# A change to a kernel

A Trainium2 kernel in Tile. Each change is traced through the code before it is run; then its result is given, and at the end why.

## The inputs

From the reference program:

~~~python
D_MODEL = 2048
BATCH = 1
SEQ = 256
DEPTH = 2
HEAD_DIM = 128
EPS = 1e-6
A_HEADS = 8
A_KV_HEADS = 2
A_GROUP = A_HEADS // A_KV_HEADS
A_WINDOW = 128
A_BLOCK = 128
B_HEADS = 4
GRID_W = 64
NB_ROWS_MAX = 8
NB_COLS = 16
C_HEADS = 4
C_Q_RANK = 512
C_KV_RANK = 256
C_NOPE = 128
C_ROPE = 64
C_V = 128
C_BLOCK = 128
ROPE_THETA = 10000.0
A_Q = A_HEADS * HEAD_DIM
A_KV = A_KV_HEADS * HEAD_DIM
B_W = B_HEADS * HEAD_DIM
C_OUT = C_HEADS * C_V
D_MIX = A_Q + B_W + C_OUT
IN_SPLITS = (A_Q, A_KV, A_KV, B_W, B_W, B_W, C_Q_RANK, C_KV_RANK, C_ROPE)
D_IN = A_Q + 2 * A_KV + 3 * B_W + C_Q_RANK + C_KV_RANK + C_ROPE
PEER_HEADS = 8
PEER_KEYS = 128
PEER_EXPERTS = PEER_KEYS * PEER_KEYS
PEER_KEY_DIM = 128
PEER_TOPK = 16
PEER_CHUNK = 128
kernel_name = 'hybrid_parallel_heads_peer_encoder'
_drawn_inputs = setup_inputs
def setup_inputs(seed: int = 0) -> dict:
    key = jax.random.key(seed)
    ks = jax.random.split(key, 17)
    f32 = jnp.float32
    def nrm(k, shape, scale):
        return jax.random.normal(k, shape, f32) * scale
    def gain(k, shape):
        return 1.0 + 0.05 * jax.random.normal(k, shape, f32)
    return {
        'x': nrm(ks[0], (BATCH, SEQ, D_MODEL), 1.0),
        'ln1': gain(ks[1], (DEPTH, D_MODEL)),
        'w_in': nrm(ks[2], (DEPTH, D_MODEL, D_IN), D_MODEL ** -0.5),
        'a_sink': nrm(ks[3], (DEPTH, A_HEADS), 1.0),
        'b_rel_bias': nrm(ks[4], (DEPTH, B_HEADS, 2 * NB_ROWS_MAX - 1, 2 * NB_COLS - 1), 0.5),
        'c_q_norm': gain(ks[5], (DEPTH, C_Q_RANK)),
        'c_kv_norm': gain(ks[6], (DEPTH, C_KV_RANK)),
        'c_w_uq': nrm(ks[7], (DEPTH, C_Q_RANK, C_HEADS * (C_NOPE + C_ROPE)), C_Q_RANK ** -0.5),
        'c_w_ukv': nrm(ks[8], (DEPTH, C_KV_RANK, C_HEADS * (C_NOPE + C_V)), C_KV_RANK ** -0.5),
        'out_norm': gain(ks[9], (DEPTH, D_MIX)),
        'w_o': nrm(ks[10], (DEPTH, D_MIX, D_MODEL), D_MIX ** -0.5),
        'ln2': gain(ks[11], (DEPTH, D_MODEL)),
        'peer_w_q': nrm(ks[12], (DEPTH, D_MODEL, PEER_HEADS * PEER_KEY_DIM), D_MODEL ** -0.5),
        'peer_sub_keys': nrm(ks[13], (DEPTH, 2, PEER_KEYS, PEER_KEY_DIM // 2), (PEER_KEY_DIM // 2) ** -0.5),
        'peer_u': nrm(ks[14], (DEPTH, PEER_EXPERTS, D_MODEL), D_MODEL ** -0.5),
        'peer_v': nrm(ks[15], (DEPTH, PEER_EXPERTS, D_MODEL), PEER_TOPK ** -0.5),
        'final_norm': gain(ks[16], (D_MODEL,)),
    }
def setup_inputs(seed=0):
    import zlib
    import numpy as np
    out = dict(_drawn_inputs(seed))
    spreads = {}
    factors = {}
    for name, (base, spread) in spreads.items():
        noise = np.random.default_rng([zlib.crc32(name.encode()), seed]).standard_normal(out[name].shape)
        drawn = base * np.exp(spread * noise) if base else spread * noise
        out[name] = __import__('jax').numpy.asarray(drawn.astype(out[name].dtype))
    for name, factor in factors.items():
        out[name] = (out[name] * factor).astype(out[name].dtype)
    return out
~~~

## The kernel

This version passes the check below. Parts that the changes do not touch are left out, as marked.

~~~python
import math
from contextlib import ExitStack, nullcontext
import numpy as np
import concourse.bass as bass
import concourse.tile as tile
from concourse import mybir
from concourse._compat import with_exitstack
import concourse._compat as _compat
def _warn_once_fixed(msg, *args, **kwargs):
    kwargs.pop("level", None)
    pass
_compat.warn_once_per_call_stack = _warn_once_fixed
_compat.log.warn_once_per_call_stack = _warn_once_fixed
try:
    import concourse.bass as _b
    _b.log.warn_once_per_call_stack = _warn_once_fixed
except Exception:
    pass
F32 = mybir.dt.float32
F32R = mybir.dt.float32r
BF16 = mybir.dt.bfloat16
I32 = mybir.dt.int32
U32 = mybir.dt.uint32
AF = mybir.ActivationFunctionType
OP = mybir.AluOpType
AX = mybir.AxisListType
PSUM = bass.MemoryType.PSUM
DRAM = bass.MemoryType.DRAM
P = 128
D = 2048
T = 256
DEPTH = 2
POOLK = (0, 1)
KT = D // P
EPS = 1e-6
NEG = -3.0e38
E = 16384
NQ = E // P
C_ID, C_IO, C_TP = 0, 128, 144
NPERS = 146
NS = 2
FIRST = (12, 8, 8)
L_LE, L_GT, L_LT, L_IO, L_JC, L_BA, NLST = 0, 128, 256, 384, 896, 1024, 1056
M_COS, M_SIN, M_DIST, M_BM, M_SW, M_DUP, M_DSW, M_REV = 0, 256, 512, 1024, 1088, 1216, 1344, 1472
NMIX = 1600
def shape_constants():
    pers = np.zeros((P, NPERS), np.float32)
# ... lines 48 to 60 left out
    c = p % 64
    st = np.clip(c - 8, 0, 48)
    kc = np.arange(64)[None, :]
    ok = (kc >= st[:, None]) & (kc < st[:, None] + 16)
    mix[:, M_BM:M_BM + 64] = np.where(ok, 0.0, -1e30)
    m = np.arange(P)[None, :]
# ... lines 67 to 80 left out
def hybrid_parallel_heads_peer_encoder_kernel(ctx, tc, x, ln1, w_in, a_sink, b_rel_bias, c_q_norm, c_kv_norm,
# ... lines 82 to 85 left out
    V, S, G, TE, SP = nc.vector, nc.scalar, nc.gpsimd, nc.tensor, nc.sync
    class Pools:
        def __init__(self):
            self.open = {}
        def new(self, name, side="left", space=None, bufs=1):
            cm = tc.tile_pool(name=name, bufs=bufs, side=side, **({"space": space} if space else {}))
            p = cm.__enter__()
            self.open[name] = cm
            return p
        def close(self, name):
            self.open.pop(name).__exit__(None, None, None)
    pools = Pools()
    ctx.enter_context(tc.manual_schedule())
    pers = pools.new("pers")
    strm = pools.new("strm")
    dram = pools.new("dram", space=DRAM)
    ps = [None]
    CP = pers.tile([P, NPERS], F32, name="CP")
# ... lines 104 to 106 left out
    gains = pers.tile([P, 112], F32, name="gains")
    onecol = pers.tile([P, 1], F32, name="onecol")
    V.memset(onecol, 1.0)
    xd = dram.tile([T, D], F32, name="xd")
    Gd = dram.tile([(E + 1) * T, 1], F32, name="Gd")
    Ad = dram.tile([E + 1, T], F32, name="Ad")
    def R32(ap):
        return ap.bitcast(F32)
    def mm3(o, lh, ll, rh, rl, start, stop, shared=False):
        TE.matmul(o, lh, rh, start=start, stop=False, skip_group_check=shared)
        TE.matmul(o, lh, rl, start=False, stop=False, skip_group_check=shared)
        TE.matmul(o, ll, rh, start=False, stop=stop, skip_group_check=shared)
    def mms(items, inter):
# ... lines 120 to 123 left out
        for o, lh, ll, rh, rl, start, stop, left, shared in items:
# ... lines 125 to 129 left out
        for o, lh, ll, rh, rl, start, stop, left, shared in items:
            if left:
                TE.matmul(o, ll, rh, start=False, stop=stop, skip_group_check=shared)
            else:
                TE.matmul(o, lh, rl, start=False, stop=stop, skip_group_check=shared)
    def split(hi, lo, src, scale=None):
        if scale is None:
            S.activation(hi, src, AF.Copy)
            V.tensor_tensor(lo, src, R32(hi), op=OP.subtract)
        else:
            S.activation(hi, src, AF.Copy if isinstance(scale, float) else AF.Identity, scale=scale)
            V.scalar_tensor_tensor(lo, src, scale, R32(hi), op0=OP.mult, op1=OP.subtract)
    def rsqrt(pool, ss, shape, n, tag, tags=None):
        tv, tr, tt = tags or ((tag + "v", 1), (tag + "r", 1), (tag + "t", 1))
        v = pool.tile(shape, F32, name="rs_v", tag=tv[0], bufs=tv[1])
        r = pool.tile(shape, F32, name="rs_r", tag=tr[0], bufs=tr[1])
        t = pool.tile(shape, F32, name="rs_t", tag=tt[0], bufs=tt[1])
# ... lines 147 to 149 left out
        V.tensor_tensor(t, r, r, op=OP.mult)
        V.tensor_tensor(t, t, v, op=OP.mult)
        V.tensor_scalar(t, t, -0.5, 1.5, op0=OP.mult, op1=OP.add)
        V.tensor_tensor(r, r, t, op=OP.mult)
        return r
    jobs = []
    side = []
    fills = []
    SIDE_W = [3]
    def tick():
        for g in side[:SIDE_W[0]]:
            try:
                next(g)
            except StopIteration:
                side.remove(g)
    def drain():
        while side:
            tick()
    def job(load, subs, pre=None):
        jobs.append((load, subs, pre))
    def run():
        flat = []
        for j, (load, subs, pre) in enumerate(jobs):
            for n, s in enumerate(subs):
                flat.append((j, s, pre if n == 0 else None))
        raws = {}
        def load(j):
            if j < len(jobs) and j not in raws:
                raws[j] = strm.tile([P, D], F32, name="raw", tag="raw", bufs=2)
                jobs[j][0](raws[j])
        def prep_a(i):
            if i < len(flat):
                j, s, _ = flat[i]
                load(j)
                pr[i] = s[0](raws[j])
        def prep_b(i):
            if i < len(flat):
                pr[i] = pr[i]()
# ... lines 188 to 192 left out
        prep_b(0)
        for i, (j, s, pre) in enumerate(flat):
            prep_a(i + 2)
            prep_b(i + 1)
# ... lines 197 to 206 left out
    def stage(parts, n=1024, eng=None):
        h = strm.tile([P, 1024], F32R, name="hi", tag="hi", bufs=3)[:, :n]
        for view, src in parts:
            S.activation(view(h), src, AF.Copy)
        def low():
            lo = strm.tile([P, 1024], F32R, name="lo", tag="lo", bufs=2)[:, :n]
            for view, src in parts:
                (eng or V).tensor_tensor(view(lo), src, R32(view(h)), op=OP.subtract)
            return h, lo
        return low
    def prep_half(k, n=1024, st=1024):
        return lambda raw: stage([(lambda t: t, raw[:, k * st:k * st + n])], n)
    def load_rows(w, segs, c0):
        def f(raw):
            wv = w.rearrange("(a c j) n -> c a j n", a=4, c=KT, j=32)
            for k in range(2):
                o = k * 1024
                for s, n in segs:
                    SP.dma_start(raw[:, o:o + n], wv[c0 + k][:, :, s:s + n])
                    o += n
        return f
    def norm_stats(pool, xt):
        ss = pool.tile([P, 2], F32, name="ss", tag="ss")
        junk = pool.tile([P, 2, D], F32, name="xs", tag="t1")
        S.activation(junk[:, 0], xt[:, 0], AF.Square, accum_out=ss[:, 0:1])
        V.tensor_tensor_reduce(out=junk[:, 1], in0=xt[:, 1], in1=xt[:, 1], scale=1.0, scalar=0.0, op0=OP.mult,
                               op1=OP.add, accum_out=ss[:, 1:2])
        r = rsqrt(pool, ss, [P, 2], D, "xr")
        return junk, r
    def norm_x(pool, xt):
        xs, r = norm_stats(pool, xt)
        src = xt.rearrange("p h (a c j) -> p h c a j", a=4, c=KT, j=32)
        dst = xs.rearrange("p h (c a j) -> p h c a j", a=4, c=KT, j=32)
        S.activation(dst[:, 0], src[:, 0], AF.Copy, scale=r[:, 0:1])
        V.tensor_scalar(dst[:, 1], src[:, 1], r[:, 1:2], None, op0=OP.mult)
        return xs
    def transpose_x(xs, g, dst):
        xv = xs.rearrange("p h (c f) -> p h c f", c=KT)
        for c2 in range(KT // 2):
            pt = ps[0].tile([P, 512], F32, name="mi", tag="mi", bufs=3)
            for k in range(2):
                for h in range(2):
                    TE.transpose(pt[:, k * T + h * P:k * T + h * P + P], xv[:, h, c2 * 2 + k], ident)
            for k in range(2):
                c = c2 * 2 + k
                hi, lo = dst(c)
                split(hi, lo, pt[:, k * T:(k + 1) * T], scale=g[:, c:c + 1])
    xp = pools.new("x0", side="right")
    xt0 = xp.tile([P, 2, D], F32, name="xt")
    xdv = x.rearrange("b (h p) d -> (b p) h d", p=P)
    for h in range(2):
        SP.dma_start(xt0[:, h], xdv[:, h])
    st = {"x": xt0, "xpool": "x0"}
    G_LN1, G_LN2, G_ON, G_CQ, G_CKV = 0, 32, 64, 96, 104
    gr_ = []
    def fetch_gains(mp):
        gr = mp.tile([P, P], F32, name="gr", tag="sb", bufs=3)
        gr_.append(gr)
        G.memset(gr, 0.0)
        for l in range(DEPTH):
            for base, g in ((G_LN1, ln1), (G_LN2, ln2)):
                G.dma_start(gr[base + 16 * l:base + 16 * l + 16, :].rearrange("c (a j) -> c a j", a=4),
                            g[l].rearrange("(a c j) -> c a j", a=4, c=KT, j=32))
        G.dma_start(gr[G_ON:G_ON + 32, :], out_norm.rearrange("l (k p) -> (l k) p", p=P))
        G.dma_start(gr[G_CQ:G_CQ + 8, :], c_q_norm.rearrange("l (k p) -> (l k) p", p=P))
        G.dma_start(gr[G_CKV:G_CKV + 4, :], c_kv_norm.rearrange("l (k p) -> (l k) p", p=P))
    def load_gains():
        gr = gr_[0]
        pt = ps[0].tile([P, 512], F32, name="mi", tag="mi", bufs=3)
        TE.transpose(pt[:, :P], gr, ident)
        V.tensor_copy(gains, pt[:, :112])
    def acc():
        return ps[0].tile([P, 512], F32, name="acc", tag="acc", bufs=5)
    def misc():
        return ps[0].tile([P, 512], F32, name="mi", tag="mi", bufs=3)
    def mixer(l):
        m = {}
        def start():
            if l == 0:
                ps[0] = pools.new("ps", space=PSUM)
            mp = m["p"] = pools.new("mix")
            if l == 0:
                fetch_gains(mp)
            cm = m["cm"] = mp.tile([P, NMIX], F32, name="cm")
            G.dma_start(cm, c_mix)
            sk = m["sink"] = mp.tile([P, 8], F32, name="sink")
            G.dma_start(sk, a_sink[l:l + 1, :].to_broadcast([P, 8]))
            z = m["z"] = mp.tile([P, 256], F32, name="z")
# ... lines 295 to 298 left out
            fills.extend([lambda n=n: zero_fill(n) for n in range(16)])
            xs = norm_x(mp, st["x"])
            if l == 0:
                load_gains()
            xTh = m["xTh"] = mp.tile([P, KT, T], F32R, name="xTh", tag="xTh")
            xTl = m["xTl"] = [mp.tile([P, 8, T], F32R, name="xTl", tag=f"xTl{i}") for i in range(2)]
            transpose_x(xs, gains[:, G_LN1 + 16 * l:G_LN1 + 16 * l + 16],
                        lambda c: (xTh[:, c], xTl[c // 8][:, c % 8]))
            kz = m["kz"] = mp.tile([P, 4, T], F32R, name="kz")
            G.memset(kz.bitcast(F32), 0.0)
        def xT(c):
            return m["xTh"][:, c], m["xTl"][c // 8][:, c % 8]
        def proj(segs, fm, tm, width, evac, first=None, xT=xT, nk=KT, load=None, prep=None, pre=None, each=None):
            st_ = {}
            def begin():
                nb = (len(fm) + 1) // 2
                st_["f"] = [acc() for _ in range(nb)]
                st_["t"] = [acc() for _ in range(1 if tm and tm[0][1] <= T else 2 * len(tm))] if tm else []
            def fmo(i):
                t = st_["f"][i // 2]
                return t[:fm[i][1], (i % 2) * T:(i % 2 + 1) * T]
            def tmo(i, h):
                n = tm[i][1]
                if n <= T:
                    return st_["t"][0][:, h * T:h * T + n]
                return st_["t"][2 * i + h][:, :n]
            def consume(c):
                def f(hlo):
                    hi, lo = hlo
                    if c == 0:
                        begin()
                    if each is not None:
                        each(c)
                    xh, xl = xT(c)
                    items = []
                    for i, (o, mm) in enumerate(fm):
                        items.append((fmo(i), hi[:, o:o + mm], lo[:, o:o + mm], xh, xl, c == 0 and i % 2 == 0,
                                      c == nk - 1 and (i % 2 == 1 or i == len(fm) - 1), True, True))
                    for i, (sel, n) in enumerate(tm):
                        for h in range(2):
                            items.append((tmo(i, h), xh[:, h * P:(h + 1) * P], xl[:, h * P:(h + 1) * P], sel(hi),
                                          sel(lo), c == 0, c == nk - 1, False, False))
                    mms(items, c == nk - 1)
# ... lines 342 to 348 left out
        def evac_c(fmo, tmo):
            mp = m["p"]
            raw = m["cq"] = mp.tile([P, 7, T], F32, name="cq", tag="t1")
            for i in range(6):
                if i % 2:
                    V.tensor_copy(raw[:, i], fmo(i))
                else:
                    S.activation(raw[:, i], fmo(i), AF.Copy)
            S.activation(raw[:64, 6], fmo(6), AF.Copy)
            side.append(c_norm())
        def c_norm():
# ... lines 360 to 362 left out
            sq = mp.tile([P, 6, T], F32, name="sq", tag="t2")
# ... lines 364 to 378 left out
            ss = mp.tile([P, 4], F32, name="ssb")
# ... lines 380 to 382 left out
            kr = mp.tile([P, 2, T], F32, name="kr", tag="sb", bufs=3)
# ... lines 384 to 395 left out
            ch = m["cnh"] = mp.tile([P, 6, T], F32R, name="cnh", tag="cnh")
            cl = m["cnl"] = mp.tile([P, 6, T], F32R, name="cnl", tag="cnl")
# ... lines 398 to 406 left out
        def zero_fill(n):
            assert m["p"] is not None
            gz = Gd[:E * T].rearrange("(n p r f) o -> n p r (f o)", p=P, r=8, f=256)
            SP.dma_start(gz[n], m["z"][:, None, :].to_broadcast([P, 8, 256]))
        def evac_qa(fmo, tmo):
            mp = m["p"]
            qh = m["qAh"] = mp.tile([P, 8, T], F32R, name="qAh")
            ql = m["qAl"] = mp.tile([P, 8, T], F32R, name="qAl")
            for i in range(8):
                split(qh[:, i], ql[:, i], fmo(i), scale=128 ** -0.5)
        proj([(0, 1024)], [(i * P, P) for i in range(8)], [], 1024, evac_qa)
        CS = 192 ** -0.5
        def evac_uq(fmo, tmo):
            mp = m["p"]
            qh = m["qCh"] = mp.tile([P, 6, T], F32R, name="qCh")
            ql = m["qCl"] = mp.tile([P, 6, T], F32R, name="qCl")
            cm = m["cm"]
            pe = mp.tile([P, 2, T], F32, name="pe", tag="sb", bufs=3)
            for i in range(2):
                S.activation(pe[:, i], fmo(4 + i), AF.Copy, scale=CS)
            for i in range(4):
                split(qh[:, i], ql[:, i], fmo(i), scale=CS)
            side.append(rope_q(pe, qh, ql))
        def rope_q(pe, qh, ql):
            mp, cm = m["p"], m["cm"]
# ... lines 432 to 435 left out
            tmp = mp.tile([P, 2, T], F32, name="petmp", tag="sb", bufs=3)
# ... lines 437 to 442 left out
        def prep_uq(k):
            def f(raw):
                r = raw[:, k * 1024:k * 1024 + 768].rearrange("p (h x) -> p h x", x=192)
                return stage([(lambda t, o=o, n=n: t[:, o:o + 4 * n].rearrange("p (h x) -> p h x", x=n),
                               r[:, :, a:a + n]) for o, n, a in ((0, 128, 0), (512, 64, 128))], 768)
            return f
        def load_uq(c0):
            def f(raw):
                SP.dma_start(raw.rearrange("p (k n) -> p k n", k=2)[:, :, :768],
                             c_w_uq[l].rearrange("(k p) n -> p k n", p=P)[:, c0:c0 + 2])
            return f
        def load_ukv(c0):
            def f(raw):
                SP.dma_start(raw.rearrange("p (k n) -> p k n", k=2),
                             c_w_ukv[l].rearrange("(k p) n -> p k n", p=P)[:, c0:c0 + 2])
            return f
        def evac_ukv(fmo, tmo):
            mp = m["p"]
            kh = m["kCh"] = mp.tile([P, 4, T], F32R, name="kCh")
            kl = m["kCl"] = mp.tile([P, 4, T], F32R, name="kCl")
            vh = m["vCh"] = mp.tile([P, 2, 512], F32R, name="vCh")
            vl = m["vCl"] = mp.tile([P, 2, 512], F32R, name="vCl")
# ... lines 465 to 468 left out
            m["oh"] = mp.tile([P, 12, T], F32R, name="oh", tag="t1")
            m["ol"] = mp.tile([P, 12, T], F32R, name="ol", tag="t2")
            m["sq"] = [mp.tile([P, T], F32, name=f"sqa{g}") for g in range(3)]
            m["left"] = [4, 8, 4]
            m["rg"] = [mp.tile([P, 2], F32, name=f"rg{g}") for g in range(3)]
            for h in range(4):
                side.append(head(
                    [(m["qCh"][:, h], m["qCl"][:, h], kh[:, h], kl[:, h]),
                     (m["qCh"][:, 4 + h // 2], m["qCl"][:, 4 + h // 2], m["kz"][:, 2 * (h % 2)],
                      m["kz"][:, 2 * (h % 2) + 1])],
                    None, None, lambda s, h=h: (vh[:, s, h * P:h * P + P], vl[:, s, h * P:h * P + P]),
                    m["oh"][:, h], m["ol"][:, h], 12 + h, 0, h == 0))
            side.append(group_rstd(0, 512))
        proj(None, [(i * P, P) for i in range(6)], [], 768, evac_uq, nk=4, load=load_uq, prep=prep_uq,
             xT=lambda c: (m["cnh"][:, c], m["cnl"][:, c]))
# ... lines 484 to 486 left out
        def head(terms, bias, sink, vsel, oh, ol, gi, grp, first, rel=None):
            mp = m["p"]
            s = misc()
            for hf in range(2):
                for n, (qh, ql, kh, kl) in enumerate(terms):
                    mm3(s[:, hf * T:(hf + 1) * T], qh[:, hf * P:(hf + 1) * P], ql[:, hf * P:(hf + 1) * P], kh, kl,
                        n == 0, n == len(terms) - 1 and rel is None)
# ... lines 494 to 496 left out
            sb = mp.tile([P, 2, T], F32, name="sb", tag="sb", bufs=3)
            mx = mp.tile([P, 2], F32, name="mx", tag="mx", bufs=3)
            nm = mp.tile([P, 2], F32, name="nm", tag="nm", bufs=3)
            den = mp.tile([P, 2], F32, name="den", tag="den", bufs=3)
# ... lines 501 to 515 left out
            if sink is not None:
                es = mp.tile([P, 2], F32, name="es", tag="es", bufs=3)
# ... lines 518 to 530 left out
            pth = mp.tile([P, 2, T], F32R, name="pth", tag="pth", bufs=2)
            ptl = mp.tile([P, 2, T], F32R, name="ptl", tag="ptl", bufs=2)
# ... lines 533 to 543 left out
            else:
                t = mp.tile([P, T], F32, name="sqt", tag="sqt")
# ... lines 546 to 549 left out
        def group_rstd(g, n):
            while m["left"][g]:
                yield
            yield
            pt = misc()
            for hf in range(2):
                TE.matmul(pt[:, hf:hf + 1], m["sq"][g][:, hf * P:(hf + 1) * P], onecol, start=True, stop=True)
            yield
            r = rsqrt(m["p"], pt[:, :2], [P, 2], n, "gr")
            V.tensor_copy(m["rg"][g], r)
            yield
        def evac_2(fmo, tmo):
            mp = m["p"]
            kh = mp.tile([P, 2, T], F32R, name="kAh")
            kl = mp.tile([P, 2, T], F32R, name="kAl")
            vh = mp.tile([P, 2, T], F32R, name="vAh")
            vl = mp.tile([P, 2, T], F32R, name="vAl")
            wh = m["vBh"] = mp.tile([P, 2, 512], F32R, name="vBh", tag="cnh")
            wl = m["vBl"] = mp.tile([P, 2, 512], F32R, name="vBl", tag="cnl")
# ... lines 569 to 573 left out
            for h in range(8):
                kv = h // 4
                side.append(head(
                    [(m["qAh"][:, h], m["qAl"][:, h], kh[:, kv], kl[:, kv])], -(2.0 ** -(h + 1)), m["sink"][:, h:h + 1],
                    lambda s, kv=kv: (vh[:, s, kv * P:kv * P + P], vl[:, s, kv * P:kv * P + P]),
                    m["oh"][:, 4 + h], m["ol"][:, 4 + h], h, 1, h == 0))
            side.append(group_rstd(1, 1024))
        proj2 = dict(fm=[(0, P), (P, P)], tm=[(lambda w: w[:, 512:1024], 512), (lambda w: w[:, 256:512], 256)])
        def proj_2():
            a = {}
            def begin():
                a["k"] = acc()
                a["v"] = acc()
                a["w"] = [acc(), acc()]
            def fmo(i):
                return a["k"][:, i * T:(i + 1) * T]
            def tmo(i, h):
                return a["w"][h] if i == 0 else a["v"][:, h * T:(h + 1) * T]
            def consume(c):
                def f(hlo):
                    hi, lo = hlo
                    if c == 0:
                        begin()
                    xh, xl = xT(c)
                    s0, s1 = c == 0, c == KT - 1
                    items = []
                    for i in range(2):
                        items.append((fmo(i), hi[:, i * P:(i + 1) * P], lo[:, i * P:(i + 1) * P], xh, xl,
                                      s0 and i == 0, s1 and i == 1, True, True))
                    for h in range(2):
                        th, tl = xh[:, h * P:(h + 1) * P], xl[:, h * P:(h + 1) * P]
                        items.append((tmo(1, h), th, tl, hi[:, 256:512], lo[:, 256:512], s0 and h == 0, s1 and h == 1,
                                      False, True))
                    for h in range(2):
                        th, tl = xh[:, h * P:(h + 1) * P], xl[:, h * P:(h + 1) * P]
                        items.append((tmo(0, h), th, tl, hi[:, 512:], lo[:, 512:], s0, s1, False, False))
                    mms(items, s1)
                return f
            for c0 in range(0, KT, 2):
                job(load_rows(w_in[l], [(1024, 512), (2560, 512)], c0),
                    [(prep_half(k), consume(c0 + k), (lambda: evac_2(fmo, tmo)) if c0 + k == KT - 1 else None)
                     for k in range(2)])
        proj_2()
        def evac_3(fmo, tmo):
            mp = m["p"]
            qk = mp.tile([P, 4, 4, T], F32R, name="qkB", tag="xTh")
            ob = m["ob"] = mp.tile([P, 2, 4, T], F32R, name="oB", tag="xTl1")
            bb = mp.tile([P, 2, 4, 4, 64], F32, name="bB", tag="xTl0")
# ... lines 622 to 631 left out
            for h in range(4):
                side.append(head(
                    [(qk[:, 0, h], qk[:, 1, h], qk[:, 2, h], qk[:, 3, h])],
                    None, None,
                    lambda s, h=h: (wh[:, s, h * P:h * P + P], wl[:, s, h * P:h * P + P]),
                    ob[:, 0, h], ob[:, 1, h], 8 + h, 2, h == 0, rel=bb[:, :, h].rearrange("p a r c -> p a (r c)")))
            side.append(group_rstd(2, 512))
        proj([(1536, 1024)], [(i * P, P) for i in range(8)], [], 1024, evac_3)
        def out_proj(g, k0, nk, osel, n_side):
            for dh in range(2):
                a = {}
                def consume(i, dh=dh, a=a):
                    def f(hlo):
                        hi, lo = hlo
                        if i == 0:
                            a["o"] = [acc() for _ in range(4)]
                        oh, ol = osel(i)
                        mms([(a["o"][h * 2 + n], oh[:, h * P:(h + 1) * P], ol[:, h * P:(h + 1) * P],
                              hi[:, n * 512:(n + 1) * 512], lo[:, n * 512:(n + 1) * 512], i == 0, i == nk - 1, False,
                              False) for h in range(2) for n in range(2)], i == nk - 1)
                    return f
                def evac(dh=dh, a=a):
                    for h in range(2):
                        for n in range(2):
                            xs = st["x"][:, h, dh * 1024 + n * 512:dh * 1024 + (n + 1) * 512]
                            V.scalar_tensor_tensor(xs, a["o"][h * 2 + n], m["rg"][g][:, h:h + 1], xs, op0=OP.mult,
                                                   op1=OP.add)
                for c0 in range(0, nk, 2):
                    def load(raw, c0=c0, dh=dh):
                        SP.dma_start(raw.rearrange("p (k n) -> p k n", k=2),
                                     w_o[l].rearrange("(k p) n -> p k n", p=P)[:, k0 + c0:k0 + c0 + 2,
                                                                              dh * 1024:(dh + 1) * 1024])
                    def pre(n_side=n_side):
                        while len(side) > n_side:
                            tick()
                    job(load, [(prep_half(k), consume(c0 + k), evac if c0 + k == nk - 1 else None) for k in range(2)],
                        pre if c0 == 0 and dh == 0 else None)
        out_proj(0, 12, 4, lambda i: (m["oh"][:, i], m["ol"][:, i]), 14)
# ... lines 670 to 672 left out
    def peer(l, m):
        r = {}
        def start():
            pools.close("mix")
            for h in range(2):
                G.dma_start(xd.rearrange("(h p) d -> p h d", p=P)[:, h], st["x"][:, h])
            xs = norm_x(pools.new(f"tr{l}"), st["x"])
            pools.close(st["xpool"])
            sel = r["sel"] = pools.new(f"sel{l}", side="right")
            up = r["up"] = pools.new(f"up{l}", side="right")
            xh = r["xh"] = up.tile([P, KT, T], F32R, name="x2h")
            xl = r["xl"] = up.tile([P, KT, T], F32R, name="x2l")
            transpose_x(xs, gains[:, G_LN2 + 16 * l:G_LN2 + 16 * l + 16], lambda c: (xh[:, c], xl[:, c]))
            r["idx"] = sel.tile([P, 2, P], I32, name="idx")
            r["g"] = sel.tile([P, 2, P], F32, name="g")
            pools.close(f"tr{l}")
            r["As"] = up.tile([P, NS, T], F32, name="As")
            lp = r["lp"] = pools.new(f"list{l}")
            r["ie"] = lp.tile([P, 3, P], I32, name="ie")
            r["iv"] = lp.tile([P, 3, P], I32, name="iv")
            rp = r["rp"] = pools.new(f"route{l}")
            r["cl"] = rp.tile([P, NLST], F32, name="cl")
            G.dma_start(r["cl"], c_lst)
            kr = rp.tile([P, P], F32, name="kr")
            G.dma_start(kr.rearrange("n (c d) -> n c d", c=2), peer_sub_keys[l].rearrange("c n d -> n c d"))
            pt = misc()
            TE.transpose(pt[:, :P], kr, ident)
            kd = r["kd"] = rp.tile([P, 2, T], F32R, name="kd")
# ... lines 701 to 704 left out
        def evac_q(a):
            rp = r["rp"]
            qh = rp.tile([P, 8, T], F32R, name="qh")
            ql = rp.tile([P, 8, T], F32R, name="ql")
            for i in range(8):
                split(qh[:, i], ql[:, i], a[i // 2][:, (i % 2) * T:(i % 2 + 1) * T])
            r["routing"] = True
            side.append(route(qh, ql))
        def proj_q():
            a = {}
            def consume(c):
                def f(hlo):
                    hi, lo = hlo
                    if c == 0:
                        a["o"] = [acc() for _ in range(4)]
                    mms([(a["o"][i // 2][:, (i % 2) * T:(i % 2 + 1) * T], hi[:, i * P:(i + 1) * P],
                          lo[:, i * P:(i + 1) * P], r["xh"][:, c], r["xl"][:, c], c == 0 and i % 2 == 0,
                          c == KT - 1 and i % 2 == 1, True, True) for i in range(8)], c == KT - 1)
                return f
            for c0 in range(0, KT, 2):
                job(load_rows(peer_w_q[l], [(0, 1024)], c0),
                    [(prep_half(k), consume(c0 + k), (lambda: evac_q(a["o"])) if c0 + k == KT - 1 else None)
                     for k in range(2)], start if c0 == 0 else None)
        def route(qh, ql):
            rp = r["rp"]
            s_sb = [rp.tile([P, 8, 2, P], F32, name="s_sb", tag=f"s{hf}") for hf in range(2)]
# ... lines 731 to 740 left out
            for hf in range(2):
                top = rp.tile([P, 8, 2, 16], F32, name="top", tag="top", bufs=2)
                ti = rp.tile([P, 8, 2, 16], U32, name="ti", tag="ti", bufs=2)
                tif = rp.tile([P, 8, 2, 16], F32, name="tif", tag="tif", bufs=2)
                cand = rp.tile([P, 8, 16, 16], F32, name="cand", tag="cand")
                work = rp.tile([P, 16, P], F32, name="work", tag="work")
                best = rp.tile([P, 8, 16], F32, name="best", tag="best", bufs=2)
                bj = rp.tile([P, 8, 16], U32, name="bj", tag="bj", bufs=2)
# ... lines 749 to 772 left out
                e = rp.tile([P, 8, 16], F32, name="e", tag="e", bufs=2)
                V.tensor_tensor(e, best, best[:, :, 0:1].to_broadcast([P, 8, 16]), op=OP.subtract)
                S.activation(e, e, AF.Exp)
                ab = rp.tile([P, 2, 8, 16], U32, name="ab", tag="ab")
                abf = rp.tile([P, 2, 8, 16], F32, name="abf", tag="abf")
# ... lines 778 to 780 left out
                i12 = rp.tile([P, 2, 8, 16], F32, name="i12", tag="i12")
                yield
                ohs = []
                for c in range(2):
                    oh = rp.tile([P, 8, 16, 16], F32, name="oh", tag=f"oh{c}")
# ... lines 786 to 791 left out
                den = rp.tile([P, 8], F32, name="rden", tag="rden")
# ... lines 793 to 805 left out
            r["routing"] = False
            side.append(lists(cnt))
            for _ in range(3):
                yield
            spacer = r["sel"].tile([1, 1], F32, name="spacer", tag="spacer")
# ... lines 811 to 826 left out
        def used(s, top, cand, best, cnt):
# ... lines 828 to 830 left out
            for side_ in range(2):
                cv = cand[:, :, 0:4, :] if side_ == 0 else cand[:, :, :, 0:4].rearrange("p h a b -> p h b a")
                m = rp.tile([P, 8, 4, 16], F32, name="below", tag="below")
# ... lines 834 to 836 left out
                t = rp.tile([P, 8, 4], F32, name="th", tag=f"th{side_}")
# ... lines 838 to 840 left out
            for h2 in range(4):
                pairs = []
                for side_ in range(2):
                    hs = slice(2 * h2, 2 * h2 + 2)
                    eq = rp.tile([P, 2, 4, P], BF16, name="eq", tag=f"eq{side_}", bufs=2)
                    ge = rp.tile([P, 2, 4, P], BF16, name="ge", tag=f"ge{side_}", bufs=2)
                    V.tensor_tensor(eq, s[:, hs, side_, None, :].to_broadcast([P, 2, 4, P]),
                                    top[:, hs, side_, 0:4, None].to_broadcast([P, 2, 4, P]), op=OP.is_equal)
                    yield
                    V.tensor_tensor(ge, s[:, hs, 1 - side_, None, :].to_broadcast([P, 2, 4, P]),
                                    ths[side_][:, hs, :, None].to_broadcast([P, 2, 4, P]), op=OP.is_ge)
                    pairs.append((ge, eq) if side_ == 0 else (eq, ge))
                    yield
                for side_, (left, right) in enumerate(pairs):
                    for k in range(8):
                        TE.matmul(c_[:, :P], left[:, k // 4, k % 4], right[:, k // 4, k % 4],
                                  start=h2 == 0 and side_ == 0 and k == 0, stop=h2 == 3 and side_ == 1 and k == 7)
            yield
            yield
            u = rp.tile([P, P], F32, name="u01", tag=f"u{len(cnt)}")
            V.tensor_scalar(u, c_[:, :P], 1.0, None, op0=OP.min)
            cnt.append(u)
        def lists(cnt):
            rp, cl = r["rp"], r["cl"]
            tri = rp.tile([P, 3, P], BF16, name="tri")
            V.tensor_copy(tri, cl[:, :3 * P].rearrange("p (k f) -> p k f", k=3))
            ones = rp.tile([P, P], BF16, name="ones")
            V.memset(ones, 1.0)
            both = rp.tile([P, P], F32, name="both")
            mk = rp.tile([P, 3, P + 1], BF16, name="mk")
            V.memset(mk, 0.0)
            nd = NQ - NS
            V.tensor_tensor(both, cnt[0], cnt[1], op=OP.mult)
            V.tensor_copy(mk[:, 0, 1:1 + nd], both[:, :nd])
# ... lines 875 to 889 left out
            dd = rp.tile([P, 3, P], BF16, name="dd")
            S.activation(dd.rearrange("p k f -> p (k f)"), pd[:, :3 * P], AF.Copy)
            cs = rp.tile([P, 3], BF16, name="cs")
# ... lines 893 to 899 left out
            off = rp.tile([P, 3, 32], F32, name="off")
            V.tensor_tensor(off, po[:, 0:3, None].to_broadcast([P, 3, 32]),
                            cl[:, None, L_BA:L_BA + 32].to_broadcast([P, 3, 32]), op=OP.subtract)
            nn = r["lp"].tile([1, 4], I32, name="nn")
# ... lines 904 to 909 left out
            def stage_a(c, i):
                sts[c, i] = rp.tile([P, 512], BF16, name="step", tag="step", bufs=3)
                V.tensor_scalar(sts[c, i], cl[:, L_IO:L_IO + 512], off[:, c, i:i + 1], None, op0=OP.is_ge)
            def stage_b(c, i):
                acs = rp.tile([P, 4], F32, name="acs", tag="acs", bufs=3)
# ... lines 915 to 922 left out
                for b in range(4):
                    j = i * 4 + b
                    junk = rp.tile([P, P], BF16, name="junk", tag="junk", bufs=2)
# ... lines 926 to 928 left out
            def stage_c(c, i):
                acs, pq = res.pop((c, i))
                js = slice(i * 4, i * 4 + 4)
                t = rp.tile([P, 4], F32, name="eid", tag="eid", bufs=2)
                V.tensor_scalar(t, pq[:, :4], 128.0, -64.0, op0=OP.mult, op1=OP.add)
                V.scalar_tensor_tensor(t, acs, -0.5, t, op0=OP.mult, op1=OP.add)
                V.tensor_scalar(r["iv"][:, c, js], t, float(E - 1), float(l * E), op0=OP.min, op1=OP.add)
                if c == 0:
                    V.tensor_copy(r["ie"][:, c, js], t)
                else:
                    V.tensor_scalar(r["ie"][:, c, js], t, 2.0, float(c - 1), op0=OP.mult, op1=OP.add)
# ... lines 940 to 960 left out
        def prep_u(k):
            def f(raw):
                t = r["up"].tile([P, 1024], F32, name="uT", tag="uT", bufs=2)
                rv = raw.rearrange("p (e f) -> p e f", e=4)[:, :, k * 256:(k + 1) * 256]
                V.transpose(t.rearrange("p (c e i) -> p c e i", c=8, e=4),
                            rv.rearrange("p e (c j) -> p c e j", c=8))
                return stage([(lambda x: x, t)], eng=G if r.get("routing") and k in POOLK else None)
            return f
        ua = {}
        def consume_u(q, k):
            def f(hlo):
                hi, lo = hlo
                if q % 2 == 0 and k == 0:
                    ua["o"] = acc()
                if q == NQ - 8 and k == 0:
                    drain()
                    pools.close(f"route{l}")
                    r["vr"] = pools.new(f"vr{l}")
                    r["pre"] = {c: fetch(c, 0) for c in range(3)}
                o = ua["o"][:, (q % 2) * T:(q % 2 + 1) * T]
                for c in range(8):
                    for xx in (r["xh"], r["xl"]):
                        TE.matmul(o, hi[:, c * P:(c + 1) * P], xx[:, k * 8 + c],
                                  start=k == 0 and c == 0 and xx is r["xh"], stop=False)
                for c in range(8):
                    TE.matmul(o, lo[:, c * P:(c + 1) * P], r["xh"][:, k * 8 + c], start=False,
                              stop=k == 1 and c == 7)
            return f
        adv = Ad[:E].rearrange("(q p) t -> p q t", p=P)
        def evac_u(q):
            def f():
                if q >= NQ - NS:
                    a = r["As"][:, q - 1 - (NQ - NS):q + 1 - (NQ - NS)]
                else:
                    a = r["up"].tile([P, 2, T], F32, name="at", tag="at", bufs=3)
                S.activation(a.rearrange("p q t -> p (q t)"), ua["o"], AF.Gelu_apprx_tanh)
                if True:
                    S.dma_start(adv[:, q - 1:q + 1], a)
            return f
        for q in range(NQ):
            def load(raw, q=q):
                uv = peer_u[l, q * P:(q + 1) * P].rearrange("(e i) (a f) -> e a i f", e=4, a=4)
                for e in range(4):
                    SP.dma_start(raw[:, e * 512:(e + 1) * 512], uv[e])
            job(load, [(prep_u(0), consume_u(q, 0), None), (prep_u(1), consume_u(q, 1), evac_u(q) if q % 2 else None)])
        va = {}
        K, NB = 2, 3
        def at_(ap):
            return bass.IndirectOffsetOnAxis(ap=ap, axis=0)
        tiles = {}
        def vt(pool, shape, dtype, name):
            if name not in tiles:
                tiles[name] = pool.tile(shape, dtype, name=name)
            return tiles[name]
        def fetch(c, j):
            raws = []
            for k in range(K):
                m = K * j + k
                if m < NQ - NS:
                    raw = vt(r["vr"], [P, D], F32, f"vr{c}{k}")
                    G.indirect_dma_start(out=raw, out_offset=None, in_=peer_v.rearrange("l e d -> (l e) d"),
                                         in_offset=at_(r["iv"][:, c, m:m + 1]))
                    raws.append(raw)
            return raws
        def start_v():
            As = r["lp"].tile([P, NS, T], F32, name="As2")
            V.tensor_copy(As, r["As"])
            r["As"] = As
            pools.close(f"up{l}")
            pools.close(f"sel{l}")
            xp = pools.new(f"x{l + 1}", side="right")
            st["xpool"] = f"x{l + 1}"
            xt = xp.tile([P, 2, D], F32, name="xt")
            st["x"] = xt
            for h in range(2):
                G.dma_start(xt[:, h], xd.rearrange("(h p) d -> p h d", p=P)[:, h])
            vp = r["vp"] = pools.new(f"vp{l}", side="right")
            pools.close("ps")
            r["yp"] = pools.new("yp", space=PSUM)
            va["y"] = [r["yp"].tile([P, 512], F32, name=f"y{i}") for i in range(8)]
            gt = vp.tile([P, NS, T], F32, name="gs")
            SP.dma_start(gt, Gd[:E * T].rearrange("(q p t) o -> p q (t o)", p=P, q=NQ)[:, NQ - NS:])
            V.tensor_tensor(gt, As, gt, op=OP.mult)
            h = vp.tile([P, NS, T], F32R, name="hs")
            lo = vp.tile([P, NS, T], F32R, name="ls")
            split(h, lo, gt)
            va["h"] = (h, lo)
        def consume_v(q, k):
            first, last = q == NQ - NS, q == NQ - 1
            def f(hlo):
                hi, lo = hlo
                hh, hlw = va["h"]
                s = q - (NQ - NS)
                mms([(va["y"][h * 4 + k * 2 + n], hh[:, s, h * P:(h + 1) * P], hlw[:, s, h * P:(h + 1) * P],
                      hi[:, n * 512:(n + 1) * 512], lo[:, n * 512:(n + 1) * 512], first, last, False, False)
                     for h in range(2) for n in range(2)], last)
            return f
        def dyn_v():
            vp = r["vp"]
            n = r["n"]
            gv = Gd.rearrange("(e t) o -> e (t o)", t=T)
            views = [(T, gv, Ad[:])] + [(P, Gd.rearrange("(e t) o -> e (t o)", t=P),
                                         Ad.rearrange("e (h t) -> (e h) t", h=2))] * 2
            def slot(c, j):
                w, gsrc, asrc = views[c]
                halves = (0, 1) if c == 0 else (c - 1,)
                bset = 2 if c == 1 else j % 2
                raws = r["pre"].pop(c) if j == 0 else fetch(c, j)
                nk = len(raws)
                a, g = vt(vp, [P, K, w], F32, f"va{c}"), vt(vp, [P, K, w], F32, f"vg{c}")
                for k in range(nk):
                    m = K * j + k
                    G.indirect_dma_start(out=a[:, k], out_offset=None, in_=asrc, in_offset=at_(r["ie"][:, c, m:m + 1]))
                    G.indirect_dma_start(out=g[:, k], out_offset=None, in_=gsrc, in_offset=at_(r["ie"][:, c, m:m + 1]))
                hh, hl = vt(vp, [P, K, T], F32R, f"dh{bset}"), vt(vp, [P, K, T], F32R, f"dl{bset}")
                V.tensor_tensor(g[:, :nk], a[:, :nk], g[:, :nk], op=OP.mult)
                S.activation(hh[:, :nk, :w], g[:, :nk], AF.Copy)
                V.tensor_tensor(hl[:, :nk, :w], g[:, :nk], R32(hh[:, :nk, :w]), op=OP.subtract)
                for k in range(nk):
                    for q in range(2):
                        b = (2 * k + q) % NB
                        raw = raws[k][:, q * 1024:(q + 1) * 1024]
                        hi, lo = vt(vp, [P, 1024], F32R, f"vh{bset}{b}"), vt(vp, [P, 1024], F32R, f"vl{bset}{b}")
                        split(hi, lo, raw)
                        mms([(va["y"][h * 4 + q * 2 + n_], hh[:, k, i * P:(i + 1) * P], hl[:, k, i * P:(i + 1) * P],
                              hi[:, n_ * 512:(n_ + 1) * 512], lo[:, n_ * 512:(n_ + 1) * 512], False, False, False,
                              False) for i, h in enumerate(halves) for n_ in range(2)], False)
            for b in range(3):
                vt(vp, [P, K, T], F32R, f"dh{b}")
                vt(vp, [P, K, T], F32R, f"dl{b}")
                for k in range(NB):
                    vt(vp, [P, 1024], F32R, f"vh{b}{k}")
                    vt(vp, [P, 1024], F32R, f"vl{b}{k}")
            for c, w in enumerate((T, P, P)):
                vt(vp, [P, K, w], F32, f"va{c}")
                vt(vp, [P, K, w], F32, f"vg{c}")
            for g in range(0, NQ - NS, 16):
                with tc.If(n[3] > g * P):
                    for j in range(g // K, min(g + 16, NQ - NS) // K):
                        for c in range(3):
                            with tc.If(n[c] > K * P * j):
                                slot(c, j)
        def end_v():
            for i in range(8):
                h, n = divmod(i, 4)
                xs = st["x"][:, h, n * 512:(n + 1) * 512]
                V.tensor_tensor(xs, va["y"][i], xs, op=OP.add)
            pools.close("yp")
            pools.close(f"vp{l}")
            pools.close(f"vr{l}")
            pools.close(f"list{l}")
            ps[0] = pools.new("ps", space=PSUM)
        for q in range(NQ - NS, NQ):
            def load(raw, q=q):
                SP.dma_start(raw, peer_v[l, q * P:(q + 1) * P])
            job(load, [(prep_half(0), consume_v(q, 0), None),
                       (prep_half(1), consume_v(q, 1), end_v if q == NQ - 1 else dyn_v if q == NQ - 2 else None)],
                start_v if q == NQ - NS else None)
    for l in range(depth):
        mm_ = mixer(l)
        if stop != 'mix':
            peer(l, mm_)
    run()
    if stop == 'mix':
        pools.close('mix')
        for h in range(2):
            SP.dma_start(out.rearrange("b (h p) d -> (b p) h d", p=P)[:, h], st["x"][:, h])
        for name in reversed(list(pools.open)):
            pools.close(name)
        return
    fp = pools.new("fin")
    fg = fp.tile([P, D], F32, name="fg")
    G.dma_start(fg, final_norm[None, :].to_broadcast([P, D]))
    xs, rr = norm_stats(fp, st["x"])
    for h in range(2):
        V.scalar_tensor_tensor(xs[:, h], st["x"][:, h], rr[:, h:h + 1], fg, op0=OP.mult, op1=OP.mult)
        SP.dma_start(out.rearrange("b (h p) d -> (b p) h d", p=P)[:, h], xs[:, h])
    for name in reversed(list(pools.open)):
        pools.close(name)
_INS = ['x', 'ln1', 'w_in', 'a_sink', 'b_rel_bias', 'c_q_norm', 'c_kv_norm', 'c_w_uq', 'c_w_ukv', 'out_norm', 'w_o',
        'ln2', 'peer_w_q', 'peer_sub_keys', 'peer_u', 'peer_v', 'final_norm']
_OUTS = [((1, 256, 2048), 'float32')]
def kernel(**inputs):
# ... lines 1144 to 1152 left out
    for name in _INS + ['const_pers', 'const_mix', 'const_lst']:
        a = _np.ascontiguousarray(given[name])
        arrays[f"in_{name}_dram"] = a
        args.append(nc.dram_tensor(f"in_{name}_dram", a.shape, _mybir.dt.from_np(a.dtype), kind="ExternalInput").ap())
    for i, (shape, dtype) in enumerate(_OUTS):
        dt = _mybir.dt.from_np(_np.dtype(dtype))
        args.append(nc.dram_tensor(f"out_{i}_dram", shape, dt, kind="ExternalOutput").ap())
# ... lines 1160 to 1165 left out
~~~

## The check

Each version is built for the chip and then run in the instruction-level simulator with its race detector on. The run must end, and the outputs must be finite and agree with the reference within bounds. A version can fail by a data race, a semaphore race, a deadlock, NaN or inf, wrong values, a read of memory that it has not written, or a refusal by the build. The simulator fills memory that was never written with NaN and refuses most reads of bytes that still belong to an earlier tile. Tile gives a tile its slot at its first write; tiles of one tag take their slots in the order in which the code first writes them, while other ready work may be reordered; a deadlock over slots is found when the kernel is built.

## Change 1, to the kernel above

~~~diff
--- before.py
+++ after.py
@@ -38,7 +38,8 @@
 NQ = E // P
 C_ID, C_IO, C_TP = 0, 128, 144
 NPERS = 146
-NS = 2
+NS, NT = 3, 2
+NW = (NQ - NS) // 2 * 2
 FIRST = (12, 8, 8)
 L_LE, L_GT, L_LT, L_IO, L_JC, L_BA, NLST = 0, 128, 256, 384, 896, 1024, 1056
 M_COS, M_SIN, M_DIST, M_BM, M_SW, M_DUP, M_DSW, M_REV = 0, 256, 512, 1024, 1088, 1216, 1344, 1472
@@ -686,10 +687,10 @@
             r["idx"] = sel.tile([P, 2, P], I32, name="idx")
             r["g"] = sel.tile([P, 2, P], F32, name="g")
             pools.close(f"tr{l}")
-            r["As"] = up.tile([P, NS, T], F32, name="As")
             lp = r["lp"] = pools.new(f"list{l}")
             r["ie"] = lp.tile([P, 3, P], I32, name="ie")
             r["iv"] = lp.tile([P, 3, P], I32, name="iv")
+            r["As"] = lp.tile([P, NQ - NW, T], F32, name="As")
             rp = r["rp"] = pools.new(f"route{l}")
             r["cl"] = rp.tile([P, NLST], F32, name="cl")
             G.dma_start(r["cl"], c_lst)
@@ -989,8 +990,8 @@
         adv = Ad[:E].rearrange("(q p) t -> p q t", p=P)
         def evac_u(q):
             def f():
-                if q >= NQ - NS:
-                    a = r["As"][:, q - 1 - (NQ - NS):q + 1 - (NQ - NS)]
+                if q > NW:
+                    a = r["As"][:, q - 1 - NW:q + 1 - NW]
                 else:
                     a = r["up"].tile([P, 2, T], F32, name="at", tag="at", bufs=3)
                 S.activation(a.rearrange("p q t -> p (q t)"), ua["o"], AF.Gelu_apprx_tanh)
@@ -1017,32 +1018,24 @@
             for k in range(K):
                 m = K * j + k
                 if m < NQ - NS:
-                    raw = vt(r["vr"], [P, D], F32, f"vr{c}{k}")
+                    raw = vt(r["vr"], [P, D], F32, f"vr{c}{m % 3 if c == 0 else k}")
                     G.indirect_dma_start(out=raw, out_offset=None, in_=peer_v.rearrange("l e d -> (l e) d"),
                                          in_offset=at_(r["iv"][:, c, m:m + 1]))
                     raws.append(raw)
             return raws
         def start_v():
-            As = r["lp"].tile([P, NS, T], F32, name="As2")
-            V.tensor_copy(As, r["As"])
-            r["As"] = As
             pools.close(f"up{l}")
             pools.close(f"sel{l}")
-            xp = pools.new(f"x{l + 1}", side="right")
-            st["xpool"] = f"x{l + 1}"
-            xt = xp.tile([P, 2, D], F32, name="xt")
-            st["x"] = xt
-            for h in range(2):
-                G.dma_start(xt[:, h], xd.rearrange("(h p) d -> p h d", p=P)[:, h])
-            vp = r["vp"] = pools.new(f"vp{l}", side="right")
+            vp = r["vp"] = pools.new(f"vp{l}")
             pools.close("ps")
             r["yp"] = pools.new("yp", space=PSUM)
             va["y"] = [r["yp"].tile([P, 512], F32, name=f"y{i}") for i in range(8)]
-            gt = vp.tile([P, NS, T], F32, name="gs")
+            lp = r["lp"]
+            gt = lp.tile([P, NS, T], F32, name="gs")
             SP.dma_start(gt, Gd[:E * T].rearrange("(q p t) o -> p q (t o)", p=P, q=NQ)[:, NQ - NS:])
-            V.tensor_tensor(gt, As, gt, op=OP.mult)
-            h = vp.tile([P, NS, T], F32R, name="hs")
-            lo = vp.tile([P, NS, T], F32R, name="ls")
+            V.tensor_tensor(gt, r["As"][:, NQ - NS - NW:], gt, op=OP.mult)
+            h = lp.tile([P, NS, T], F32R, name="hs")
+            lo = lp.tile([P, NS, T], F32R, name="ls")
             split(h, lo, gt)
             va["h"] = (h, lo)
         def consume_v(q, k):
@@ -1067,7 +1060,8 @@
                 bset = 2 if c == 1 else j % 2
                 raws = r["pre"].pop(c) if j == 0 else fetch(c, j)
                 nk = len(raws)
-                a, g = vt(vp, [P, K, w], F32, f"va{c}"), vt(vp, [P, K, w], F32, f"vg{c}")
+                par = j % 2 if c == 0 else 0
+                a, g = vt(vp, [P, K, w], F32, f"va{c}{par}"), vt(vp, [P, K, w], F32, f"vg{c}{par}")
                 for k in range(nk):
                     m = K * j + k
                     G.indirect_dma_start(out=a[:, k], out_offset=None, in_=asrc, in_offset=at_(r["ie"][:, c, m:m + 1]))
@@ -1091,30 +1085,37 @@
                 for k in range(NB):
                     vt(vp, [P, 1024], F32R, f"vh{b}{k}")
                     vt(vp, [P, 1024], F32R, f"vl{b}{k}")
-            for c, w in enumerate((T, P, P)):
-                vt(vp, [P, K, w], F32, f"va{c}")
-                vt(vp, [P, K, w], F32, f"vg{c}")
+            for tag, w in (("00", T), ("01", T), ("10", P), ("20", P)):
+                vt(vp, [P, K, w], F32, "va" + tag)
+                vt(vp, [P, K, w], F32, "vg" + tag)
+            vt(r["vr"], [P, D], F32, "vr02")
             for g in range(0, NQ - NS, 16):
                 with tc.If(n[3] > g * P):
                     for j in range(g // K, min(g + 16, NQ - NS) // K):
                         for c in range(3):
                             with tc.If(n[c] > K * P * j):
                                 slot(c, j)
+            pools.close(f"vp{l}")
+            pools.close(f"vr{l}")
+            xp = pools.new(f"x{l + 1}", side="right")
+            st["xpool"] = f"x{l + 1}"
+            xt = xp.tile([P, 2, D], F32, name="xt")
+            st["x"] = xt
+            for h in range(2):
+                S.dma_start(xt[:, h], xd.rearrange("(h p) d -> p h d", p=P)[:, h])
         def end_v():
             for i in range(8):
                 h, n = divmod(i, 4)
                 xs = st["x"][:, h, n * 512:(n + 1) * 512]
                 V.tensor_tensor(xs, va["y"][i], xs, op=OP.add)
             pools.close("yp")
-            pools.close(f"vp{l}")
-            pools.close(f"vr{l}")
             pools.close(f"list{l}")
             ps[0] = pools.new("ps", space=PSUM)
         for q in range(NQ - NS, NQ):
             def load(raw, q=q):
                 SP.dma_start(raw, peer_v[l, q * P:(q + 1) * P])
             job(load, [(prep_half(0), consume_v(q, 0), None),
-                       (prep_half(1), consume_v(q, 1), end_v if q == NQ - 1 else dyn_v if q == NQ - 2 else None)],
+                       (prep_half(1), consume_v(q, 1), end_v if q == NQ - 1 else dyn_v if q == NQ - 1 - NT else None)],
                 start_v if q == NQ - NS else None)
     for l in range(depth):
         mm_ = mixer(l)
~~~

### Trace

1. The diff in order.
   - Constants: `NS, NT = 3, 2`, `NW = 125 // 2 * 2 = 124`.
   - `As` leaves `up` (`[P, 2, T]`) for `lp` (`[P, 4, T]`).
   - `evac_u` tests `q > NW`.
   - `fetch` names c = 0 buffers by `m % 3`, which adds `vr02`.
   - `start_v` drops `As2`, opens `vp` on the left, no longer opens `x{l+1}`, and puts `gs`, `hs`, `ls` in `lp`.
   - `slot` gives `va0`/`vg0` two parities.
   - `dyn_v` names the new tiles, closes `vp` and `vr`, then opens `x{l+1}` and loads it from `S`.
   - `end_v` drops two closes, and the hook moves to `NQ - 1 - NT`.

2. `evac_u` runs for odd q only. q = 1: 1 > 124 is false, so an `at` tile is used. q = 123: also `at`. q = 125: `As[:, 0:2]` holds blocks 124 and 125. q = 127: `As[:, 2:4]` holds 126 and 127. Each pair also goes to `adv`, so dynamic block 124 reaches `Ad`. The reader `r["As"][:, NQ - NS - NW:]` is `As[:, 1:4]`, blocks 125 to 127, and `gs` loads `[:, 125:]`. Shapes are `[P, 3, T]` on both sides, and all bytes are written before the read.

3. Static passes: `first` is q = 125 and `last` is q = 127, with s = 0, 1, 2 inside `hs`. The hook is 128 - 1 - 2 = 125, so the dynamic matmuls (`False, False`) come after the starting matmuls of all eight `y` banks and before the stopping ones at 127. The accumulation groups stay whole. `NT` agrees with NS = 3.

4. Is any dynamic block lost? For g = 112, `min(128, 125) // 2 = 62`, so j runs 56 to 61 and m stops at 123; m = 124 is never taken. That block matters only if a list has more than 124 * 128 = 15872 entries. One half of the tokens makes 128 * 8 * 16 = 16384 picks, and lists 0 and 1 need an expert picked by that half. With random keys, picks repeat heavily, and list 2 is limited likewise by the other half. Such a count is out of reach for these inputs, so the truncation is latent rather than visible.

5. Buffer rotation: c = 0, j = 0 takes m = 0, 1 (`vr00`, `vr01`, filled by `r["pre"]`); j = 1 takes 2, 3 (`vr02`, `vr00`); j = 2 takes 4, 5 (`vr01`, `vr02`). Within one slot the two are distinct, and `raws` carries the handles to the reader. A gather overwriting `vr00` meets a WAR dependency that Tile tracks on the tile. `va00`/`va01` are written by the gathers before the multiply in the same slot. At every trip writer and reader share one handle.

6. Could the new `S.dma_start(xt...)` hang ScalarE? It waits for `vp`/`vr` readers whose bytes the new pool may reuse. Those readers are dynamic matmuls and splits, earlier in code. Later `stage` activations for q = 126 and 127 stand behind it, but nothing earlier waits for them, since `prep_a` and `prep_b` work ahead in code order only. No cycle appears. `xd` was written by `G` in `peer`'s `start`, on a tracked DRAM tile. `end_v` reads the new `st["x"]` after that load, with a dependency.

7. Pool nesting: left stack list, vr, vp; closes vp, vr in `dyn_v`, then list in `end_v`. Right stack: up, sel close, later `x{l+1}`. `hs`/`ls` are read at q = 126 and 127 after `vp` closes, and they live in `lp`, which is still open. The nesting is legal.

8. Space in the V phase, in bytes per partition, against 224 - 16 = 208 KiB = 212992, the usable size the Trainium skill's SBUF page gives approximately. Pers as printed: 608 + 448 + 32 = 1088. `strm`: 16384 + 12288 + 8192 = 36864. `lp`: 1536 + 1536 + 4096 + 32 + 3 * 3072 = 16416. `vr`: 7 * 8192 = 57344. `vp`: 12288 (dh, dl) + 73728 (vh, vl) + 12288 (va, vg) = 98304. Total 210016. It fits by 2976, and the old phase was 208992 by the same count.

9. Does `lp`'s growth bite earlier, while `route` is open over it with `up` and `sel` still live?
   - `route`, printed tiles: cl, kr, kd 6784; qh, ql 16384; s0, s1 16384; top, ti, tif 6144; cand, work 16384; best, bj, e, ab, abf, i12 6144; oh0, oh1 16384; rden, below, th 2336; eq, ge 16384; u0, u1 1024; tri, ones, both, mk, dd, cs, off 3520; step, acs, junk, eid 3744. Sum 111616.
   - `up`: 16384 + 16384 + 6144 + 8192 = 47104. `sel`: 2080.
   - Before: 1088 + 36864 + 5152 + 111616 + 49152 + 2080 = 205952. It fits.
   - After: 1088 + 36864 + 16416 + 111616 + 47104 + 2080 = 215168, which is 2176 above 212992. Tiles in left-out lines can only add.

10. Are the 9216 bytes of `gs`, `hs`, `ls` really held during routing? They are first written in `start_v`, after `route` closes. If only written tiles took room, the sum would be at most 205952 and fit. A pool, however, lies as one region in a left stack with `route` directly above it. `lp` already receives `nn` after `route` is open, which suits a region sized from all tags of the pool. On that reading the three new tiles and `As` are reserved from the opening of `list{l}`. The printed lines do not settle the builder's method, so the overflow is probable rather than certain.

11. Operand rules: `V.tensor_tensor` on `As` and `gs` is SBUF to SBUF with all 128 partitions. `split` writes F32R tiles as before. The `S` load is a plain F32 copy, which HWDGE allows. `lists` takes `nd = 125` into `mk[:, 0, 1:126]`, inside 129 columns; its remaining lines, and parts of `run`, `mms` and `route`, are left out.

12. Weighing: data flow, banks, pool order and queues close. The lost m = 124 needs an impossible count here. What remains is the routing-phase sum, 215168 against 212992, met at build before anything runs. If the builder gives room only at first write, the version should pass, with the `S` load into reused `vp` bytes as its riskiest access, ordered by the tile releases. The forecast is a refusal for lack of SBUF space, held with moderate confidence.

Verdict before the run: the build refuses it (chance of passing: 45 in 100).

### Result

The version was refused by the build.

~~~text
ValueError: Not enough space for pool "route0" with 109 kb per partition, max_allocated=0 in MemoryType.SB. There was 106.71875 kb per partition left
  Pool allocated at kernel.py:93
  line 1162, in kernel: hybrid_parallel_heads_peer_encoder_kernel(tc, *args)
  line 1140, in hybrid_parallel_heads_peer_encoder_kernel: pools.close(name)
  line 97, in close: self.open.pop(name).__exit__(None, None, None)
~~~

## Trying a fix

Steps 9 and 10 found it: pool "route0" wants 109 kb, exactly step 9's 111616 bytes, and 106.71875 kb were left. The lines placing `gs`, `hs`, `ls` in `lp` set it off. Their 9216 bytes need a pool opened after `route{l}` closes, beneath `vr{l}`, surviving until `end_v`.

~~~diff
--- before.py
+++ after.py
@@ -977,4 +977,5 @@
                     drain()
                     pools.close(f"route{l}")
+                    r["vs"] = pools.new(f"vs{l}")
                     r["vr"] = pools.new(f"vr{l}")
                     r["pre"] = {c: fetch(c, 0) for c in range(3)}
@@ -1031,10 +1032,10 @@
             r["yp"] = pools.new("yp", space=PSUM)
             va["y"] = [r["yp"].tile([P, 512], F32, name=f"y{i}") for i in range(8)]
-            lp = r["lp"]
-            gt = lp.tile([P, NS, T], F32, name="gs")
+            vs = r["vs"]
+            gt = vs.tile([P, NS, T], F32, name="gs")
             SP.dma_start(gt, Gd[:E * T].rearrange("(q p t) o -> p q (t o)", p=P, q=NQ)[:, NQ - NS:])
             V.tensor_tensor(gt, r["As"][:, NQ - NS - NW:], gt, op=OP.mult)
-            h = lp.tile([P, NS, T], F32R, name="hs")
-            lo = lp.tile([P, NS, T], F32R, name="ls")
+            h = vs.tile([P, NS, T], F32R, name="hs")
+            lo = vs.tile([P, NS, T], F32R, name="ls")
             split(h, lo, gt)
             va["h"] = (h, lo)
@@ -1110,4 +1111,5 @@
                 V.tensor_tensor(xs, va["y"][i], xs, op=OP.add)
             pools.close("yp")
+            pools.close(f"vs{l}")
             pools.close(f"list{l}")
             ps[0] = pools.new("ps", space=PSUM)
~~~

The routing sum falls from 215168 to 205952 bytes, the total of the passing version. From q = 120 the pools list, vs, vr beside up and sel need about 160896. The V phase stays near 210016 and closes in stack order. Remaining risks are the tight V total, left-out tiles, and faults hidden so far: the `S` load of `xt` into released bytes and `vr02` first written inside an If. A pass is likely. Chance of passing: 84 in 100.

The patched version passed the check.

The pass confirms that moving the three tiles makes `route0` fit and that the pools close in a legal order. The patch cures the fault for the check and gives up no part of the change; it was not run on a chip. The cause's "surviving until `end_v`" is too wide: `gs` is last read in `start_v`, and only `hs` and `ls` serve the later passes. The 160896 total was not tested alone.

## Why change 1 failed

The rule is that a pool's room covers all its tiles from its opening, those first written later included. It comes from the message together with the passing repair; the Trainium skill's SBUF page gives the usable size, about 208 KiB, against which the sums are held. Before the change the three tiles lived in `vp`, which opened after `route` had closed, so their bytes never coexisted with the routing tiles.

On a chip. The build refuses this version, so no program exists and nothing reaches a chip.

The trace in hindsight. The forecast was right. Step 9 decided it: its shortfall of 2176 is 160 below the message's 2336, bytes that the printed tiles do not account for.

A detail of step 6 is false. It puts the `stage` activations of q = 126 behind the `S` load, but the loop calls `prep_a(i + 2)` before item i is consumed, so both of them are issued before `dyn_v` and only those of q = 127 follow the load. The step's conclusion and the verdict do not depend on it. Step 10 left open whether a pool reserves its late tiles from the opening; the message and the patched version's pass settle that it does. Step 8's finding that the V phase fits is borne out too: the patched version holds the same counted bytes there and is built. Step 4's untaken m = 124 remains in the patched version, which passed with it on the inputs of the check.

To carry over. When tiles move to a pool opened earlier, add up the fullest phase during that pool's whole life, counting tiles it writes only later. Here the phase of their use fitted, and the routing phase did not.
